# A change to a kernel

A Trainium2 kernel in Tile. Each change is traced through the code before it is run; then its result is given, and at the end why.

## The inputs

From the reference program:

~~~python
D_MODEL = 1024
BATCH = 1
SEQ = 256
DEPTH = 2
ROPE_THETA = 10000.0
NORM_EPS = 1e-6
Q_BLOCK = 128
NEG_INF = -1e30
FORCE_SCORE = 1e6
DA_HEADS = 4
DA_HEAD_DIM = 64
DA_V_DIM = 2 * DA_HEAD_DIM
SSM_HEADS = 8
SSM_HEAD_DIM = 64
SSM_D_INNER = SSM_HEADS * SSM_HEAD_DIM
SSM_GROUPS = 2
SSM_STATE = 128
SSM_CONV = 4
SSM_CHUNK = 256
SSM_CONV_CH = SSM_D_INNER + 2 * SSM_GROUPS * SSM_STATE
NSA_HEADS = 8
NSA_KV_GROUPS = 2
NSA_HEAD_DIM = 64
NSA_CMP_BLOCK = 32
NSA_CMP_STRIDE = 16
NSA_SEL_BLOCK = 64
NSA_TOP_N = 16
NSA_WINDOW = 512
NSA_KV = NSA_KV_GROUPS * NSA_HEAD_DIM
MLA_HEADS = 4
MLA_Q_RANK = 256
MLA_KV_RANK = 128
MLA_NOPE_DIM = 128
MLA_ROPE_DIM = 64
MLA_V_DIM = 128
D_FF = 2816
N_EXPERTS = 8
TOP_K = 2
EVEN_SPLITS = (DA_HEADS * 2 * DA_HEAD_DIM, DA_HEADS * 2 * DA_HEAD_DIM, DA_HEADS * DA_V_DIM,
               SSM_D_INNER, SSM_CONV_CH, SSM_HEADS)
EVEN_IN = sum(EVEN_SPLITS)
EVEN_MIX = DA_HEADS * DA_V_DIM + SSM_D_INNER
ODD_IN = sum(ODD_SPLITS)
~~~

The reference program's inputs, by name, type and shape:

~~~text
x: float32 [1, 256, 1024]
ev_norm_mix: float32 [1, 1024]
ev_w_in: float32 [1, 1024, 3080]
da_q_gain: float32 [1, 64]
da_k_gain: float32 [1, 64]
da_lambda: float32 [1, 4, 64]
da_subln_gain: float32 [1, 128]
ssm_conv_w: float32 [1, 4, 1024]
ssm_conv_b: float32 [1, 1024]
ssm_dt_bias: float32 [1, 8]
ssm_a_log: float32 [1, 8]
ssm_d: float32 [1, 8]
ssm_norm_gain: float32 [1, 512]
ev_w_out: float32 [1, 1024, 1024]
ev_norm_ffn: float32 [1, 1024]
ffn_w_gate: float32 [1, 1024, 2816]
ffn_w_up: float32 [1, 1024, 2816]
ffn_w_down: float32 [1, 2816, 1024]
od_norm_mix: float32 [1, 1024]
od_w_in: float32 [1, 1024, 1752]
nsa_q_gain: float32 [1, 64]
nsa_k_gain: float32 [1, 3, 64]
nsa_cmp_pos: float32 [1, 2, 32, 64]
nsa_cmp_w1: float32 [1, 2, 2048, 64]
nsa_cmp_w2: float32 [1, 2, 64, 64]
mla_cq_gain: float32 [1, 256]
mla_ckv_gain: float32 [1, 128]
mla_w_uq: float32 [1, 256, 768]
mla_w_ukv: float32 [1, 128, 1024]
mla_qn_gain: float32 [1, 128]
mla_qr_gain: float32 [1, 64]
mla_kn_gain: float32 [1, 128]
mla_kr_gain: float32 [1, 64]
od_w_out: float32 [1, 1024, 1024]
od_norm_ffn: float32 [1, 1024]
moe_router: float32 [1, 1024, 8]
moe_w_gate: float32 [1, 8, 1024, 2816]
moe_w_up: float32 [1, 8, 1024, 2816]
moe_w_down: float32 [1, 8, 2816, 1024]
~~~

## The kernel

This version passes the check below. Parts that the changes do not touch are left out, as marked.

~~~python
import math
from contextlib import ExitStack
import numpy as np
import concourse.bass as bass
import concourse.tile as tile
from concourse import mybir
from concourse._compat import with_exitstack
F32 = mybir.dt.float32
F32R = mybir.dt.float32r
I32 = mybir.dt.int32
U32 = mybir.dt.uint32
AF = mybir.ActivationFunctionType
OP = mybir.AluOpType
AX = mybir.AxisListType
PSUM = bass.MemoryType.PSUM
P = 128
EPS = 1e-6
NEG = -1e30
FC = 11
LAM0 = 0.8 - 0.6 * math.exp(-0.3 * 0)
CP = [("ident", 128), ("u3", 384), ("negm", 128), ("cc", 128), ("ss", 128)]
C0 = [("strict", 128), ("wdt", 64), ("gq", 64), ("gqs", 64), ("gk", 64), ("gks", 64),
      ("convw", 32), ("convb", 8), ("dtb", 8), ("alog", 8), ("dsk", 8), ("lam", 256),
      ("gsub", 128), ("gssd", 512), ("gffn0", 8)]
C1 = [("gmix1", 8), ("cc15", 64), ("ss15", 64), ("g32", 2), ("rep", 128), ("mskr", 4),
# ... lines 26 to 32 stand in the diff
        d[n] = (o, w)
        o += w
    return d, o
SPECS = {"cp": CP, "c0": C0, "c1": C1, "c2": C2}
OFF = {k: _offsets(v) for k, v in SPECS.items()}
LA = 3
RAW = 4
# ... lines 40 to 47 stand in the diff
class _Op:
    __slots__ = ("i", "alts", "preds", "succs", "allocs", "touch", "late", "start")
class Recorder:
    ENG = ("PE", "Activation", "DVE", "Pool", "SP")
    SAME, HOP, HOP_PE = 0.13, 0.14, 0.22
# ... lines 53 to 56 left out
    def __init__(self):
        self.on, self.late = False, 0
        self.rings, self.ring_of, self.held = {}, {}, {}
        self.reset()
    def reset(self):
        self.ops, self.wr, self.rd, self.first = [], {}, {}, {}
        self.fence, self.since = None, []
        self.when = {}
    def tile(self, pool, shape, dt, key, bufs, **kw):
        t = pool.tile(shape, dt, bufs=bufs, **kw)
        self.rings[key] = bufs
        self.ring_of[t.tensor.name] = key
        return t
    @staticmethod
    def region(ap):
        if ap.space == bass.MemoryType.DRAM:
            return None
        dims = ap.ap
        p0, f0 = divmod(ap.offset, dims[0][0])
        f1 = f0 + 1 + sum(s * (n - 1) for s, n in dims[1:])
        return ap.tensor.name, p0, p0 + dims[0][1], f0, f1, ap.space == PSUM
    def add(self, alts, outs, ins, table=None):
# ... lines 79 to 81 left out
        rr = [r for r in map(self.region, ins) if r is not None]
        ww = [r for r in map(self.region, outs) if r is not None]
        o.touch = {r[0] for r in rr + ww}
        o.start = max((t for r in rr for lo, hi, t in self.when.get(r[0], ()) if lo < r[4] and r[3] < hi), default=0.0)
        for n in o.touch:
            if n in self.ring_of and n not in self.wr and n not in self.held:
                o.allocs.append(n)
                self.first[n] = o.i
            elif n in self.first:
                o.preds.add(self.first[n])
            self.wr.setdefault(n, [])
            self.rd.setdefault(n, [])
        pe = alts[0][0] == "PE"
# ... lines 95 to 103 left out
        for r in rr:
            self.rd[r[0]].append((o.i, r, pe))
        for r in ww:
            self.wr[r[0]].append((o.i, r, pe))
        if table == "load":
            o.preds.update(self.since)
            self.since = []
            if self.fence is not None:
                o.preds.add(self.fence)
            self.fence = o.i
        elif table == "use":
            if self.fence is not None:
                o.preds.add(self.fence)
            self.since.append(o.i)
        self.ops.append(o)
    def hold(self, tiles):
        self.held.update({ap.tensor.name: True for ap in tiles if ap.tensor.name in self.ring_of})
    def flush(self, keep=(), busy={}):
        ops = self.ops
        for o in ops:
            for j in o.preds:
                ops[j].succs.append(o.i)
        keepn = {ap.tensor.name for ap in keep}
        self.held = {n: True for n in self.held if any(n in o.touch for o in ops)}
        tail = [0.0] * len(ops)
        for o in reversed(ops):
            tail[o.i] = min(a[1] for a in o.alts) + max((tail[j] + self.HOP for j in o.succs), default=0.0)
        best = None
        for alpha, *way, late, after in self.WAYS:
            give = (0.0, late, after, 4.0)
            span, log = self.run([tail[o.i] - alpha * o.i - give[o.late] for o in ops], keepn, busy, way)
            if best is None or span < best[0]:
                best = span, log
        for n in [n for n in self.held if n not in keepn]:
            del self.held[n]
        self.hold(keep)
        for _, _, alt in best[1]:
            alt[2]()
        self.span = best[0]
        self.reset()
    def hop(self, e, f):
        if e == f:
            return 0.0 if e in ("PE", "SP") else self.SAME
        return self.HOP_PE if "PE" in (e, f) else self.HOP
# ... lines 148 to 150 left out
    def run(self, prio, keepn, held_up, way):
# ... lines 152 to 154 left out
        for o in ops:
            for n in o.touch:
                left[n] = left.get(n, 0) + 1
            for n in o.allocs:
                order.setdefault(self.ring_of[n], []).append(n)
# ... lines 160 to 162 left out
        used = dict(live)
# ... lines 164 to 173 left out
        rank = {n: i for k in order for i, n in enumerate(order[k])}
        alive = {k: set() for k in {*order, *(self.ring_of[n] for n in self.held)}}
        def room(n):
# ... lines 177 to 253 left out
class Proxy:
    def __init__(self, rec, name, eng, cost):
        self.rec, self.name, self.eng, self.cost = rec, name, eng, cost
# ... lines 257 to 305 left out
def kernel_body(ctx: ExitStack, tc: tile.TileContext, a, out: bass.AP):
    nc = tc.nc
    rec = Recorder()
    T = Proxy(rec, "PE", nc.tensor, pe_cost)
    V = Proxy(rec, "DVE", nc.vector, dve_cost)
    S = Proxy(rec, "Activation", nc.scalar, act_cost)
# ... lines 312 to 316 left out
    smp = ctx.enter_context(tc.tile_pool(name="sm", bufs=1))
    wkp = ctx.enter_context(tc.tile_pool(name="wk", bufs=1))
    psp = ctx.enter_context(tc.tile_pool(name="ps", bufs=1, space=PSUM))
    class scope:
        def __init__(self, name):
            self.st = ExitStack()
            self.name, self.pool = name, self.st.enter_context(tc.tile_pool(name="act" + name, bufs=1))
# ... lines 324 to 327 left out
    def tw(n=512, np_=P, dt=F32):
        return rec.tile(wkp, [P, 512], dt, "tw", TW, name="tw")[:np_, :n]
    def pa():
        return rec.tile(psp, [P, 512], F32, "ps", 8, name="ps")
    def small(shape, name, bufs=None, dt=F32):
        bufs = bufs or (6 if name in ("rs_o1", "nm", "sums") else 4 if name[:2] in ("rs", "ss") else 2)
        return rec.tile(smp, shape, dt, "sm" + name, bufs, name=name)
    def gtile(shape, dt, name, bufs=1):
        return rec.tile(glob, shape, dt, "gl" + name, bufs, name=name)
    def resid():
        return gtile([P, 2048], F32, "xres", 2).rearrange("p (b d) -> p b d", b=2)
# ... lines 339 to 351 left out
        def f(n, lo=0, hi=None):
            o, w = OFF[pk][0][n]
            return packs[pk][:, o + lo:o + (w if hi is None else hi)]
        return f
    kp, k0, k1, k2 = kf("cp"), kf("c0"), kf("c1"), kf("c2")
    def fence(name):
        S.preload_act_table_set(name, table="load")
    def tact(out_, in_, func, **kw):
        return S.activation(out_, in_, func, table="use", **kw)
# ... lines 361 to 370 left out
    def flex(out_, in_, scale=None):
# ... lines 372 to 379 left out
    def load(src, t=None, pieces=1, n=2048):
        r = raw_tile() if t is None else t
        step = -(-n // pieces)
        for c in [0, 1024, 512, 1536] if pieces == 4 else range(0, n, step):
            dma(r[:, c:min(n, c + step)], src[:, c:min(n, c + step)])
        return r[:, :n]
# ... lines 386 to 393 left out
    def unit(src, n=2048):
        return split(load(src, n=n), n)
# ... lines 396 to 404 left out
    def mmx(o, l, r, start, stop):
        T.matmul(o, l, r, start=start, stop=stop, skip_group_check=True)
    def bc(ap, shape):
        return ap.to_broadcast(shape)
    def rstd(ss, n, dim, np_=P, out_=None):
        r = small([P, n], f"rs_r{n}")[:np_]
        tact(r, ss, AF.Ln, scale=1.0 / dim, bias=eps[:np_])
        tact(r, r, AF.Exp, scale=-0.5)
# ... lines 413 to 417 left out
        o = small([P, n], f"rs_o{n}")[:np_] if out_ is None else out_
        V.scalar_tensor_tensor(o, t, 1.5, r, op0=OP.add, op1=OP.mult)
        return o
    def norm_heads(src, nh, d, np_=P):
        ss = small([P, nh], f"ss{nh}")[:np_]
        sqv = tw(nh * d, np_).rearrange("p (h d) -> p h d", d=d)
        if nh == 1:
            S.activation(sqv, src, AF.Square, accum_out=ss)
        else:
            S.activation(sqv, src, AF.Square)
            V.reduce_sum(ss, sqv, axis=AX.X)
        r = rstd(ss, nh, d, np_)
        xnv = tw(nh * d, np_).rearrange("p (h d) -> p h d", d=d)
        either([xnv], [src, r],
               (V, [("tensor_tensor", (xnv, src, bc(r[:, :, None], [np_, nh, d]), OP.mult), {})]),
               (S, [("activation", (xnv[:, h], src[:, h], AF.Copy), {"scale": r[:, h:h + 1]}) for h in range(nh)]))
        return xnv
    def rope(xn, nh, tab, dst, np_=P):
        bv = tw(nh * 64, np_).rearrange("p (h d) -> p h d", d=64)
        V.tensor_tensor(bv[:, :, 0:32], xn[:, :, 32:64], bc(tab[:, 1, None, 0:32], [np_, nh, 32]), OP.mult)
        V.tensor_tensor(bv[:, :, 32:64], xn[:, :, 0:32], bc(tab[:, 1, None, 32:64], [np_, nh, 32]), OP.mult)
        V.tensor_tensor(dst, xn, bc(tab[:, 0, None, :], [np_, nh, 64]), OP.mult)
        V.tensor_tensor(dst, dst, bv, OP.add)
    def rope_table(g, gs, name, scale=None):
        t = at([P, 2, 2, 64], name) if isinstance(name, str) else name
        cc = kp("cc").rearrange("p (b d) -> p b d", b=2)
        ss = kp("ss").rearrange("p (b d) -> p b d", b=2)
        G.tensor_tensor(t[:, :, 0, :], cc, bc(g[:, None, :], [P, 2, 64]), OP.mult)
        G.tensor_tensor(t[:, :, 1, :], ss, bc(gs[:, None, :], [P, 2, 64]), OP.mult)
        if scale is not None:
            G.tensor_scalar(t, t, scale, None, op0=OP.mult)
        return t
    def block_rstd(x, b, out_=None):
        scr = tw().bitcast(mybir.dt.bfloat16)
        ss = small([P, 1], "ssx")
        S.activation(scr, x[:, b, :], AF.Square, accum_out=ss)
        return rstd(ss, 1, 1024, out_=out_)
    def feat_tiles():
        return (gtile([P, 8, 256], F32R, "fh"), gtile([P, 8, 256], F32R, "fl"))
    def split_gain(h, l, s, gain):
        flex(h, s, gain)
        V.scalar_tensor_tensor(l, s, gain, h.bitcast(F32), op0=OP.mult, op1=OP.subtract)
    def transposes(srcs, dst_ps):
        for i, s in enumerate(srcs):
            T.transpose(dst_ps[:, i * P:(i + 1) * P], s, ident)
    def feat_of(x, gain):
        h = feat_tiles()
        rs = [block_rstd(x, b) for b in range(2)]
        for kq in range(4):
            tp = pa()
            transposes([x[:, b, (2 * kq + i) * P:(2 * kq + i + 1) * P] for i in range(2) for b in range(2)], tp)
            for i in range(2):
                k = 2 * kq + i
                split_gain(h[0][:, k, :], h[1][:, k, :], tp[:, i * 256:(i + 1) * 256], gain[:, k:k + 1])
        return h, rs
    def proj_tok(h, units, n, evac):
        ps = [pa() for b in range(2)]
        for u, (wh, wl) in enumerate(units):
            for b in range(2):
                for kk in range(4):
                    k = 4 * u + kk
                    mm3(ps[b][:, :n], h[0][:, k, b * P:(b + 1) * P], h[1][:, k, b * P:(b + 1) * P],
                        wh[:, kk * n:(kk + 1) * n], wl[:, kk * n:(kk + 1) * n], k == 0, k == 7)
# ... lines 481 to 483 left out
        def f(b, ps):
            raw = tw().rearrange("p (h d) -> p h d", d=64)
            flex(raw.rearrange("p h d -> p (h d)"), ps, rx[b])
            xn = norm_heads(raw, 8, 64)
            rot = tw().rearrange("p (h d) -> p h d", d=64)
            rope(xn, 8, tab[:, b], rot)
            tp = pa()
            transposes([rot[:, 2 * i:2 * i + 2, :].rearrange("p h d -> p (h d)") for i in range(4)], tp)
            flex(dstT[:, :, b * P:(b + 1) * P], tp.rearrange("p (i t) -> p i t", i=4))
        return f
    def mask_add(ps):
        mmx(ps, identr, negmr, False, True)
    def softmax_exp(s2, pr, sums):
        n = s2.shape[1]
        nm = small([P, 2], "nm")
        V.tensor_reduce(nm[:, :n], s2, axis=AX.X, op=OP.max, negate=True)
        for c in range(n):
            tact(pr[:, c, :], s2[:, c, :], AF.Exp, bias=nm[:, c:c + 1], accum_out=sums[:, c:c + 1])
# ... lines 502 to 505 left out
        tp = pa()
# ... lines 507 to 510 left out
    class MixProj:
        def __init__(self, x, w, wrow):
            self.x, self.w, self.wrow = x, w, wrow
            self.mT = feat_tiles()
            self.o = resid()
        def feat(self, u, b, lo, src):
            mT, n = self.mT, src.shape[1] // P
            tp = pa()
            transposes([src[:, i * P:(i + 1) * P] for i in range(n)], tp)
            tv = tp[:, :n * P].rearrange("p (i t) -> p i t", i=n)
            ks = slice(4 * u + lo, 4 * u + lo + n)
            hh = mT[0][:, ks, b * P:(b + 1) * P]
            flex(hh, tv)
            V.tensor_tensor(mT[1][:, ks, b * P:(b + 1) * P], tv, hh.bitcast(F32), OP.subtract)
        def weights(self, u):
            return [unit(self.w[self.wrow + 2 * u + c]) for c in range(2)]
        def half(self, u, ws, b):
            mT = self.mT
            src = self.x if u else self.o
            for c, (wh, wl) in enumerate(ws):
                cs = slice(c * 512, (c + 1) * 512)
                ps = pa()
                for kk in range(4):
                    k = 4 * u + kk
                    mm3(ps, mT[0][:, k, b * P:(b + 1) * P], mT[1][:, k, b * P:(b + 1) * P],
# ... lines 536 to 543 stand in the diff
                if n == 2:
                    self.free += more[1]
                self.make()
            rec.late = 0
# ... lines 548 to 569 stand in the diff
            return u
    def ff_order(w, bases):
        ch = [w_ for b in bases for w_ in range(b, b + 3 * FC, 3)]
        o = []
        for i, c in enumerate(ch):
            o += [w[c], w[c + 1]]
            if i:
                o.append(w[ch[i - 1] + 2])
        return o + [w[ch[-1] + 2]]
    def ff_gu(st, xs, gu, u, ahead=True):
        wh, wl = st.next(ahead)
        for b in range(len(xs)):
            for kk in range(4):
                k = 4 * u + kk
                mm3(gu[b], xs[b][0][:, k, :], xs[b][1][:, k, :], wh[:, kk * 512:(kk + 1) * 512],
                    wl[:, kk * 512:(kk + 1) * 512], k == 0, k == 7)
    def ff_act(gu, scales, act=None):
        hs = []
        for b in range(len(gu)):
            si = tw(256)
            (act or tact)(si, gu[b][:, 0:256], AF.Silu, scale=scales[b])
            hh = tw(256)
            V.scalar_tensor_tensor(hh, gu[b][:, 256:512], scales[b], si, op0=OP.mult, op1=OP.mult)
            hs.append(hh)
        return hs
    def ff_tr(hs):
        n = 2 * len(hs) * P
        tp = pa()
        transposes([h[:, i * P:(i + 1) * P] for i in range(2) for h in hs], tp)
        th, tl = tw(n, dt=F32R), tw(n, dt=F32R)
        S.activation(th, tp[:, :n], AF.Copy)
        V.tensor_tensor(tl, tp[:, :n], th.bitcast(F32), OP.subtract)
        return th, tl
    def ff_dn(st, t, yps, first, last):
        wh, wl = st.next()
        nb = len(yps)
        order = [(b, i, hf) for b in range(nb) for i in range(2) for hf in range(2)]
        for b, i, hf in sorted(order, key=lambda o: o[2]) if last else order:
            rec.late = HALF if last and hf else 0
            sl = slice((i * nb + b) * P, (i * nb + b + 1) * P)
            ws = slice(i * 1024 + hf * 512, i * 1024 + (hf + 1) * 512)
            mm3(yps[b][hf], t[0][:, sl], t[1][:, sl], wh[:, ws], wl[:, ws], first and i == 0, last and i == 1)
    man = ExitStack()
    man.enter_context(tc.manual_schedule())
    rec.on = True
# ... lines 615 to 623 left out
    raw0 = [load(a["w0"][u], pieces=2) for u in range(2)]
# ... lines 625 to 631 left out
    for k in range(8):
        split_gain(hT[0][:, k, :], hT[1][:, k, :], xrv[:, k, :], gmix[:, k:k + 1])
    rx = [block_rstd(x0, b) for b in range(2)]
    rrow_ps = pa()
    for b in range(2):
        mmx(rrow_ps[:, b * P:(b + 1) * P], bc(rx[b], [P, P]), ident, True, True)
# ... lines 638 to 640 left out
    S.activation(dth, k0("wdt"), AF.Copy)
# ... lines 642 to 647 left out
    ea = small([P, 8], "ea", 1)
    tact(ea, k0("alog"), AF.Exp)
# ... lines 650 to 652 left out
    le = small([P, 2], "le")
    V.reduce_sum(le, lt, axis=AX.X)
    tact(le, le, AF.Exp)
    nlam = small([P, 1], "nlam", 1)
    V.tensor_tensor(nlam, le[:, 1:2], le[:, 0:1], OP.subtract)
    V.tensor_scalar(nlam, nlam, -LAM0, None, op0=OP.add)
    for g in range(2):
        ps = [pa() for i in range(2)]
        for u in range(2):
            wh, wl = split(raw0[u]) if g == 0 else unit(a["w0"][2 + u])
            for c in range(4):
                o = ps[c // 2][:, (c % 2) * 256:(c % 2) * 256 + 256]
                for kk in range(4):
                    k = 4 * u + kk
                    sl = slice(kk * 512 + c * P, kk * 512 + (c + 1) * P)
                    mmx(o, wh[:, sl], hT[0][:, k, :], k == 0 and c % 2 == 0, False)
                    mmx(o, wh[:, sl], hT[1][:, k, :], False, False)
                    mmx(o, wl[:, sl], hT[0][:, k, :], False, k == 7)
        if g == 0:
            fence(SILU)
        for c in range(4):
            j = 4 * g + c
            o = ps[c // 2][:, (c % 2) * 256:(c % 2) * 256 + 256]
            xb = tw(260)
            G.memset(xb[:, 0:4], 0.0)
            V.tensor_tensor(xb[:, 4:260], o, rrow, OP.mult)
            cv = tw(256)
            S.activation(cv, xb[:, 1:257], AF.Identity, scale=convw[:, j, 0:1], bias=k0("convb", j, j + 1))
            for w in range(1, 4):
                V.scalar_tensor_tensor(cv, xb[:, 1 + w:257 + w], convw[:, j, w:w + 1], cv, op0=OP.mult, op1=OP.add)
            tact(xbs[:, j, :], cv, AF.Silu)
# ... lines 684 to 702 left out
    tact(ab, ab, AF.Exp, scale=-1.0)
    d2 = small([P, 16], "sp_d")
    V.tensor_scalar(d2, ab, 2.0, None, op0=OP.add)
# ... lines 706 to 714 left out
    V.scalar_tensor_tensor(pl, pl, 1.0, s1, op0=OP.add, op1=OP.mult)
    V.tensor_scalar(d2, dtf, 0.0, None, op0=OP.max)
# ... lines 717 to 728 left out
        tp = pa()
# ... lines 730 to 732 left out
    yps = [pa() for b in range(2)]
    for h in range(8):
# ... lines 735 to 745 left out
        hs = slice(h * 64, (h + 1) * 64)
# ... lines 747 to 759 left out
    for b in range(2):
# ... lines 761 to 765 left out
        on = norm_heads(y.rearrange("p (g d) -> p g d", d=256), 2, 256)
# ... lines 767 to 774 left out
    for b in range(2):
        K = P * (b + 1)
        ops = pa()
        for hp_ in range(2):
# ... lines 779 to 805 left out
            on = norm_heads(ops[:, cs].rearrange("p (h d) -> p h d", d=P), 2, P)
# ... lines 807 to 815 left out
    xs = [(hT[0][:, :, b * P:(b + 1) * P], hT[1][:, :, b * P:(b + 1) * P]) for b in range(2)]
    st = Stream(ff_order(a["ffn"], [0]))
    hs, y4 = None, [[None] * 2] * 2
    for c in range(FC + 1):
        if c < FC:
            gu = [pa() for b in range(2)]
            ff_gu(st, xs, gu, 0)
        if c:
            tt_ = ff_tr(hs)
# ... lines 825 to 830 left out
        if c < FC:
            hs = ff_act(gu, rx1)
# ... lines 833 to 845 left out
    mo = scope("m")
# ... lines 847 to 854 left out
    used = [0, 0]
    def piece(i, n):
        lo, used[i] = used[i], used[i] + n
# ... lines 858 to 893 left out
        V.tensor_scalar(gt, gt, 1.0, None, op0=OP.add)
# ... lines 895 to 909 left out
        tp = pa()
# ... lines 911 to 920 left out
        tp = pa()
# ... lines 922 to 941 left out
        tp = pa()
# ... lines 943 to 947 left out
        tp = pa()
# ... lines 949 to 955 left out
        tp = pa()
# ... lines 957 to 975 left out
    tact(he, hz, AF.Exp, scale=-1.0)
    V.tensor_scalar(he, he, 1.0, None, op0=OP.add)
# ... lines 978 to 988 left out
    V.tensor_tensor(ckx, bc(ckr[:, None, :], [32, 2, 64]), bc(g32, [32, 2, 64]), OP.mult)
    cvx = tw(P, 32).rearrange("p (g d) -> p g d", g=2)
    V.tensor_tensor(cvx, bc(cps[1][0:32, None, 0:64], [32, 2, 64]), bc(g32, [32, 2, 64]), OP.mult)
    cxp = pa()
    T.transpose(cxp[:, 0:32], ckx.rearrange("p g d -> p (g d)"), ident[0:32, 0:32])
    mmx(cxp[:, 128:256], k1("rep")[0:32, :], cvx.rearrange("p g d -> p (g d)"), True, True)
# ... lines 995 to 997 left out
    V.tensor_tensor(cvb, bc(cxp[:, None, 128:256], [P, 4, P]), bc(k1("mskr")[:, :, None], [P, 4, P]), OP.mult)
    mixt = [[part(2, 512 * b, 512), part(1, 512 * b, 512)] for b in range(2)]
    for b in range(2):
# ... lines 1001 to 1004 left out
        for i in range(2):
            for c in range(2):
                h = 2 * i + c
                o = sp[c][:, i * 256:i * 256 + K]
                mmx(o, qnT[:, h, ts], knT[:, h, 0:K], i == 0, False)
                mmx(o, qrT[64 * c:64 * c + 64, i, ts], krT[64 * c:64 * c + 64, 0:K], False, False)
                mask_add(sp[c][:, i * 256 + b * P:i * 256 + K])
        sums = small([P, 2, 2], "sums4")
        for c in range(2):
# ... lines 1014 to 1016 left out
            for i in range(2):
                h = 2 * i + c
                for j in range(b + 1):
                    o = (i * (b + 1) + j) * P
                    mmx(ops[:, h * P:(h + 1) * P], pt[:, o:o + P], vm[:, j, h * P:(h + 1) * P], j == 0, j == b)
        sf = sums.rearrange("p i c -> p (i c)")
        V.reciprocal(sf, sf)
        V.tensor_tensor(mixt[b][1].rearrange("p (h d) -> p h d", d=P), ops.rearrange("p (h d) -> p h d", d=P),
                        bc(sf[:, :, None], [P, 4, P]), OP.mult)
# ... lines 1026 to 1032 left out
    for b in range(2):
# ... lines 1034 to 1038 left out
        for r in range(4):
            mmx(cp[:, r * 32:(r + 1) * 32], qT[:, r, ts], ckb, True, True)
        ce = tw(P)
        cev = ce.rearrange("p (h n) -> p h n", n=16)
        V.tensor_tensor(cev, cp[:, 0:P].rearrange("p (h n) -> p h n", n=16), bc(cneg[:, b, None, :], [P, 8, 16]), OP.add)
        cm = small([P, 8], "cm")
        V.reduce_max(cm, cev, axis=AX.X)
        V.tensor_tensor(cev, cev, bc(cm[:, :, None], [P, 8, 16]), OP.subtract)
        tact(ce, ce, AF.Exp)
        V.reduce_sum(cm, cev, axis=AX.X)
        V.reciprocal(cm, cm)
        V.tensor_tensor(cm, cm, gates[:, b, 0].rearrange("p r g -> p (r g)"), OP.mult)
        V.tensor_tensor(cev, cev, bc(cval[:, b, None, :], [P, 8, 16]), OP.mult)
        tp = pa()
# ... lines 1053 to 1056 left out
        mmx(oc, ct, cvb.rearrange("p r c -> p (r c)"), True, True)
        V.tensor_tensor(obv, oc.rearrange("p (h d) -> p h d", d=64), bc(cm[:, :, None], [P, 8, 64]), OP.mult)
        ops = [pa() for br in range(2)]
        sums = small([P, 4, 2, 2], "nsums")
        for r in range(4):
            sp = [pa() for g in range(2)]
            for br in range(2):
                for g in range(2):
                    mmx(sp[g][:, br * 256:br * 256 + K], qT[64 * g:64 * g + 64, r, ts], ksT[br][64 * g:64 * g + 64, 0:K],
                        br == 0, False)
            for g in range(2):
# ... lines 1068 to 1073 left out
                for br in range(2):
                    for j in range(b + 1):
                        o = (br * (b + 1) + j) * P
                        mmx(ops[br][:, cs], pt[:, o:o + P], vn[:, j, br * P + g * 64:br * P + g * 64 + 64], j == 0, j == b)
            fs = small([P, 2, 2], "nfs")
            V.reciprocal(fs, sums[:, r].rearrange("p g c -> p c g"))
            V.tensor_tensor(fs, fs, gates[:, b, 1:3, r, :], OP.mult)
            for br in range(2):
                for g in range(2):
                    oh_ = obv[:, 2 * r + g, :]
                    V.scalar_tensor_tensor(oh_, ops[br][:, (2 * r + g) * 64:(2 * r + g + 1) * 64], fs[:, br, g:g + 1], oh_,
                                           op0=OP.mult, op1=OP.add)
# ... lines 1086 to 1089 left out
    x3 = mp.o
    fence(EXPLN)
    u3r = tw(256, dt=F32R)
    G.tensor_copy(u3r, u3[:, 0:256])
    iota, rt = k2("iota"), k2("router").rearrange("p (k e) -> p k e", k=8)
    rg = tw(64).rearrange("p (k e) -> p k e", k=8)
    G.tensor_tensor(rg, rt, bc(k2("gf1k")[:, :, None], [P, 8, 8]), OP.mult)
# ... lines 1097 to 1102 stand in the diff
        lps = pa()
        for i in range(2):
            cs = slice(i * 512, (i + 1) * 512)
            tp = pa()
            transposes([x3[:, b, (4 * i + j) * P:(4 * i + j + 1) * P] for j in range(4)], tp)
            xt = tw()
            flex(xt, tp)
            for kk in range(4):
                T.matmul(lps[:, 0:8], xt[:, kk * P:(kk + 1) * P], rg[:, 4 * i + kk, :], start=i + kk == 0,
                         stop=i == 1 and kk == 3)
            flex(xnh[:, b, cs], x3[:, b, cs])
            V.tensor_tensor(xnl[:, b, cs], x3[:, b, cs], xnh[:, b, cs].bitcast(F32), OP.subtract)
        lg = small([P, 8], "lg")
        V.tensor_copy(lg, lps[:, 0:8])
        t8 = small([P, 8], "t8")
        V.max(out=t8, in_=lg)
        i8 = small([P, 8], "i8", dt=U32)
        V.max_index(out=i8, in_max=t8, in_values=lg)
        fi = small([P, 2], "fi")
        V.tensor_scalar(fi, i8[:, 0:2], 1.0, None, op0=OP.add)
        s1 = small([P, 8], "sel1")
        V.tensor_scalar(s1, iota[:, 0:8], fi[:, 0:1], None, op0=OP.is_equal)
        s2 = small([P, 8], "sel2")
        V.tensor_scalar(s2, iota[:, 0:8], fi[:, 1:2], None, op0=OP.is_equal)
        V.tensor_tensor(m[:, b, :], s1, s2, OP.add)
        rec.late = AFTER
        block_rstd(x3, b, rx3)
        d = small([P, 1], "d21")
        V.tensor_tensor(d, t8[:, 1:2], t8[:, 0:1], OP.subtract)
        e2 = small([P, 1], "e2")
        tact(e2, d, AF.Exp, scale=rx3)
        V.tensor_scalar(d, e2, 1.0, None, op0=OP.add)
        V.reciprocal(d, d)
        V.tensor_tensor(e2, e2, d, OP.mult)
        V.tensor_scalar(s2, s2, e2, None, op0=OP.mult)
        V.scalar_tensor_tensor(gate[:, b, :], s1, d, s2, op0=OP.mult, op1=OP.add)
        rec.late = 0
    pp, pm = pa(), pa()
    mf = m.rearrange("p b e -> p (b e)")
# ... lines 1142 to 1169 stand in the diff
            for b in range(2):
                mmx(sp[:, e:e + 1], ohs[:, b, e, :].bitcast(F32), rows[:, b:b + 1], b == 0, b == 1)
        V.tensor_copy(dst, sp[:, 0:n])
    def oht_of(oh0, oh1):
        tp = pa()
        transposes([oh0.bitcast(F32), oh1.bitcast(F32)], tp)
        t = tw(256, dt=F32R)
        V.tensor_copy(t, tp[:, 0:256])
        return t
    def y_split(yps):
        rec.late = 0
        y = [(tw(dt=F32R), tw(dt=F32R)) for i in range(2)]
        for i in range(2):
            rec.late = HALF if i else 0
            S.activation(y[i][0], yps[i], AF.Copy)
            V.tensor_tensor(y[i][1], yps[i], y[i][0].bitcast(F32), OP.subtract)
        return y
    def scatter(t, y, g, acc, store=False):
        for i in range(2):
            rec.late = HALF if i else 0
            cs = slice(i * 512, (i + 1) * 512)
            for b in range(2):
                sp = pa()
                T.matmul(sp, t[:, b * P:(b + 1) * P], y[i][0], start=True, stop=False)
                T.matmul(sp, t[:, b * P:(b + 1) * P], y[i][1], start=False, stop=True)
                V.scalar_tensor_tensor(acc[:, b, cs], sp, g(b), acc[:, b, cs], op0=OP.mult, op1=OP.add)
# ... lines 1196 to 1290 stand in the diff
    mo.close()
def pack(**inp):
    f = np.float32
    def bcast(v):
        v = np.asarray(v).reshape(1, -1)
        return np.broadcast_to(v, (P, v.shape[1]))
# ... lines 1297 to 1307 left out
    xb = win[:, 2048:3072]
    wdt = win[:, 3072:3080]
    wout = inp["ev_w_out"][0]
    def outunits(w):
        r = []
        for u in range(2):
            for c in range(2):
                r.append(w[u * 512:(u + 1) * 512, c * 512:(c + 1) * 512].reshape(4, P, 512).transpose(1, 0, 2)
                         .reshape(P, 2048))
        return np.stack(r)
    w0 = np.concatenate([cunits(xb[:, :512]), cunits(xb[:, 512:]), cunits(z), cunits(q), cunits(k), cunits(v),
                         outunits(wout)])
    def ffn_units(wg, wu, wd):
        r = np.empty((FC, 3, P, 2048), f)
        g = wg.reshape(2, 4, P, FC, 256)
        u = wu.reshape(2, 4, P, FC, 256)
        v4 = r[:, 0:2].reshape(FC, 2, P, 4, 512)
        v4[..., 0:256] = g.transpose(3, 0, 2, 1, 4)
        v4[..., 256:512] = u.transpose(3, 0, 2, 1, 4)
        r[:, 2] = wd.reshape(FC, 2, P, 1024).transpose(0, 2, 1, 3).reshape(FC, P, 2048)
        return r.reshape(FC * 3, P, 2048)
    ffn = ffn_units(inp["ffn_w_gate"][0], inp["ffn_w_up"][0], inp["ffn_w_down"][0])
    i = np.arange(P)
    tri = (i[:, None] <= i[None, :]).astype(f)
    one = np.ones((P, P), f)
    inv = f(1) / (10000.0 ** (np.arange(0, 64, 2, dtype=f) / f(64)).astype(np.float64)).astype(f)
# ... lines 1334 to 1338 left out
    cs = {
        "ident": np.eye(P, dtype=f), "u3": np.concatenate([tri, one, tri], 1),
        "strict": (i[None, :] < i[:, None]).astype(f),
        "negm": np.where(i[None, :] <= i[:, None], f(0), f(NEG)),
# ... lines 1343 to 1367 left out
    moe = np.stack([ffn_units(inp["moe_w_gate"][0, e], inp["moe_w_up"][0, e], inp["moe_w_down"][0, e])
                    for e in range(8)]).reshape(8 * FC * 3, P, 2048)
# ... lines 1370 to 1373 left out
    pos = inp["nsa_cmp_pos"][0].reshape(2, 16, P)
    pos = np.stack([pos[0, :8], pos[0, 8:], pos[1, :8], pos[1, 8:]], -1).transpose(1, 0, 2).reshape(P, 32)
# ... lines 1376 to 1378 left out
    cs.update({
        "gmix1": kmaj(inp["od_norm_mix"][0]), "iota": np.broadcast_to(i.astype(f) + f(1), (P, P)),
        "cc15": np.concatenate([cos, cos], 1)[endp], "ss15": np.concatenate([-sin, sin], 1)[endp],
        "g32": (np.arange(2)[None, :] == gi[:, None]).astype(f), "rep": rep,
        "mskr": (np.arange(4)[None, :] == (i // 32)[:, None]).astype(f),
        "cneg": np.where(valid, f(0), f(NEG)).reshape(P, 32), "cval": valid.astype(f).reshape(P, 32),
        "nq": bcast(inp["nsa_q_gain"][0]), "nqs": bcast(swap(inp["nsa_q_gain"][0])),
        "nk": bcast(nk), "nks": bcast(np.concatenate([swap(nk[j]) for j in range(3)])),
        "mqr": bcast(inp["mla_qr_gain"][0]), "mqrs": bcast(swap(inp["mla_qr_gain"][0])),
        "mkr": bcast(inp["mla_kr_gain"][0]), "mkrs": bcast(swap(inp["mla_kr_gain"][0])),
        "mqn": kmaj(inp["mla_qn_gain"][0]), "mkn": kmaj(inp["mla_kn_gain"][0]),
        "gcq": kmaj(inp["mla_cq_gain"][0]), "gckv": kmaj(inp["mla_ckv_gain"][0]),
# ... lines 1391 to 1396 stand in the diff
        for n, w in spec:
            assert d[n].shape == (P, w), (n, d[n].shape, w)
        return np.ascontiguousarray(np.concatenate([d[n] for n, _ in spec], 1).astype(f, copy=False))
    return {
        "xT": np.ascontiguousarray(x.T.reshape(8, P, 256).transpose(1, 0, 2).reshape(P, 2048)),
        "x": np.ascontiguousarray(x.reshape(2, P, 1024).transpose(1, 0, 2)),
        "gmix0": np.ascontiguousarray(kmaj(inp["ev_norm_mix"][0])),
        **{n: cat(sp) for n, sp in SPECS.items()}, "w0": w0, "ffn": ffn,
        "w1a": w1a, "w1": w1, "wuq": wuq, "wukv": wukv, "wc1": wc1.reshape(P, 2048), "moe": moe,
    }
# ... lines 1407 to 1413 stand in the diff
        args[name] = nc.dram_tensor(f"in_{name}_dram", v.shape, mybir.dt.from_np(v.dtype), kind="ExternalInput").ap()
    out = nc.dram_tensor("out_0_dram", (256, 1024), F32, kind="ExternalOutput").ap()
    with tile.TileContext(nc) as tc:
        kernel_body(tc, args, out)
    r = _run(nc, [arrays], core_ids=[0])
    return r.results[0]["out_0_dram"].reshape(1, 256, 1024)
~~~

## The check

Each version is built for the chip and then run in the instruction-level simulator with its race detector on. The run must end, and the outputs must be finite and agree with the reference within bounds. A version can fail by a data race, a semaphore race, a deadlock, NaN or inf, wrong values, a read of memory that it has not written, or a refusal by the build. The simulator fills memory that was never written with NaN and refuses most reads of bytes that still belong to an earlier tile. Tile gives a tile its slot at its first write; tiles of one tag take their slots in the order in which the code first writes them, while other ready work may be reordered; a deadlock over slots is found when the kernel is built.

## Change 1, to the kernel above

~~~diff
--- before.py
+++ after.py
@@ -26,7 +26,7 @@
       ("cneg", 32), ("cval", 32), ("nq", 64), ("nqs", 64), ("nk", 192), ("nks", 192),
       ("mqr", 64), ("mqrs", 64), ("mkr", 64), ("mkrs", 64), ("mqn", 1), ("mkn", 1),
       ("gcq", 2), ("gckv", 1), ("pos", 32), ("w2", 64)]
-C2 = [("iota", 128), ("router", 64), ("gf1k", 8)]
+C2 = [("iota", 128), ("router", 64), ("gf1k", 8), ("korder", 8), ("eid", 8), ("room", 8)]
 def _offsets(spec):
     o, d = 0, {}
     for n, w in spec:
@@ -40,8 +40,10 @@
 HL = 4
 TW = 12
 CH = 512
-LATER = 66
-XG = 33
+XG = 12
+BIG = 4
+HALFP = 64
+LAG = 3
 LATE, AFTER, HALF = 1, 2, 3
 EXPLN = "natural_log_exp_and_others"
 SILU = "silu_and_others"
@@ -536,8 +538,9 @@
                         wh[:, kk * 512:(kk + 1) * 512], wl[:, kk * 512:(kk + 1) * 512], kk == 0, kk == 3)
                 V.tensor_tensor(self.o[:, b, cs], src[:, b, cs], ps, OP.add)
     class Stream:
-        def __init__(self, srcs, more=((), ())):
-            self.srcs, self.raws, self.made, self.i, self.pause = srcs, [], [], 0, False
+        def __init__(self, srcs, more=((), ()), whole=None):
+            self.srcs, self.raws, self.made, self.i = srcs, [], [], 0
+            self.whole = whole or [False] * len(srcs)
             self.free, self.used = [(raw_tile, len(srcs))] * RAW + list(more[0]), []
             rec.late = LATE
             for n in range(LA + 1):
@@ -548,22 +551,32 @@
         def load(self):
             while self.free and len(self.raws) < len(self.srcs):
                 j = len(self.raws)
+                if rec.on and callable(self.srcs[j]):
+                    return
                 place, last = self.free.pop(0)
                 if j < last:
                     self.used.append((place, last))
-                    self.raws.append(load(self.srcs[j], place(), 4 if j >= len(self.srcs) - 3 else 1))
+                    src = self.srcs[j]
+                    self.raws.append(load(src() if callable(src) else src, place(), 4 if j >= len(self.srcs) - 3 else 1))
         def make(self):
             n = len(self.made)
             if n < len(self.srcs):
                 self.load()
+                if self.whole[n]:
+                    self.made.append(self.raws[n])
+                    return
                 self.made.append(split(self.raws[n]))
                 self.raws[n] = None
                 self.free.append(self.used[n])
                 self.load()
+        def done(self):
+            self.raws[self.i - 1] = None
+            self.free.append(self.used[self.i - 1])
+            self.load()
         def tiles(self):
-            return [t for m in self.made if m is not None for t in m] + [r for r in self.raws if r is not None]
+            return ([t for m in self.made if isinstance(m, tuple) for t in m] + [r for r in self.raws if r is not None])
         def next(self, ahead=True):
-            if self.i and ahead and not self.pause:
+            if self.i and ahead:
                 self.make()
             self.i += 1
             u, self.made[self.i - 1] = self.made[self.i - 1], None
@@ -1097,6 +1110,8 @@
     xnh, xnl = (mo([P, 2048], n, F32R).rearrange("p (b d) -> p b d", b=2) for n in ("xnh", "xnl"))
     m = mo([P, 2, 8], "m", F32R)
     gate, posm = (mo([P, 2, 8], n) for n in ("gate", "posm"))
+    gateo, poso, posx = (mo([P, 2, 8], n) for n in ("gateo", "poso", "posx"))
+    ids = mo([P, 8], "ids", I32)
     rows, slots = mo([P, 2], "rows"), mo([P, 8], "slots")
     for b in range(2):
         rx3 = rows[:, b:b + 1]
@@ -1142,28 +1157,65 @@
     mmx(pp[:, 0:16], u3r[:, 0:P], mf, True, False)
     mmx(pp[:, 8:16], u3r[:, P:256], m[:, 0, :], False, True)
     V.tensor_tensor(posm.rearrange("p b e -> p (b e)"), pp[:, 0:16], mf.bitcast(F32), OP.mult)
+    for b in range(2):
+        mmx(pm[:, 0:8], u3r[:, P:256], m[:, b, :], b == 0, b == 1)
+    eid, room = k2("eid"), k2("room")
+    grid = [P, 8, 8]
+    def rowed(t):
+        return bc(t[:, None, :], grid)
+    def columned(t):
+        return bc(t[:, :, None], grid)
+    def table(name):
+        return small([P, 64], name, 1).rearrange("p (i j) -> p i j", i=8)
+    key, rank = small([P, 8], "key", 1), small([P, 8], "rank", 1)
+    V.scalar_tensor_tensor(key, pm[:, 0:8], 8.0, k2("korder"), op0=OP.mult, op1=OP.add)
+    above, perm = table("above"), table("perm")
+    V.tensor_tensor(above, rowed(key), columned(key), OP.is_gt)
+    V.reduce_sum(rank, above, axis=AX.X)
+    V.tensor_tensor(perm, rowed(rank), columned(eid), OP.is_equal)
+    def ordered(dst, src):
+        t = table("ord")
+        V.tensor_tensor(t, perm, rowed(src), OP.mult)
+        V.reduce_sum(dst, t, axis=AX.X)
+    for b in range(2):
+        ordered(poso[:, b, :], posm[:, b, :])
+    idf = small([P, 8], "idf", 1)
+    ordered(idf, eid)
+    V.tensor_copy(ids, idf)
     rec.late = AFTER
     for b in range(2):
-        mmx(pm[:, 0:8], u3r[:, P:256], m[:, b, :], b == 0, b == 1)
-    most = small([P, 1], "most", 1)
-    V.reduce_max(most, pm[:, 0:8], axis=AX.X)
+        ordered(gateo[:, b, :], gate[:, b, :])
+    cnt, most = small([P, 8], "cnt", 1), small([P, 1], "most", 1)
+    ordered(cnt, pm[:, 0:8])
+    V.tensor_tensor(cnt, cnt, room, OP.add)
+    V.reduce_max(most, cnt, axis=AX.X)
     mosti = mo([P, 1], "mosti", I32)
     V.tensor_copy(mosti, most)
+    V.tensor_scalar(cnt, rank, BIG - 0.5, float(P - HALFP), op0=OP.is_gt, op1=OP.mult)
+    V.tensor_scalar(cnt, cnt, -float(P), None, op0=OP.add)
+    V.tensor_tensor(posx, posm, bc(cnt[:, None, :], [P, 2, 8]), OP.add)
     rec.late = 0
+    def one_hot(t, pos):
+        V.tensor_scalar(t, iota, pos, None, op0=OP.is_equal)
     def one_hots(p):
         t = tw(dt=F32R).rearrange("p (b e s) -> p b e s", b=2, e=2)
         for b in range(2):
-            for e in range(2):
-                V.tensor_scalar(t[:, b, e, :], iota, posm[:, b, 2 * p + e:2 * p + e + 1], None, op0=OP.is_equal)
+            one_hot(t[:, b, 0, :], (poso if p else posm)[:, b, p:p + 1])
+            V.tensor_scalar(t[:, b, 1, :].rearrange("p (i s) -> p i s", i=2), bc(iota[:, None, 0:HALFP], [P, 2, HALFP]),
+                            poso[:, b, BIG + p:BIG + p + 1], None, op0=OP.is_equal)
         return t
     oh = {0: one_hots(0)}
-    def gather(k, n, xg, ohs):
-        o = pa()[:, 0:n * P]
+    def gather(k, ohs, xb=None, xs=None):
+        lo, hi = 0 if xb else P, P + HALFP if xs is not None else P
+        o = pa()[:, lo:hi]
         for i, src in enumerate((xnh, xnl)):
             for b in range(2):
-                mmx(o, src[:, b, k * P:(k + 1) * P], ohs(b), i + b == 0, i + b == 2)
-        o = o.rearrange("p (e s) -> p e s", e=n)
-        split_gain(xg[0][:, k], xg[1][:, k], o, k2("gf1k", k, k + 1))
+                mmx(o, src[:, b, k * P:(k + 1) * P], ohs(b)[:, lo:hi], i + b == 0, i + b == 2)
+        gain = k2("gf1k", k, k + 1)
+        if xb:
+            split_gain(xb[0][:, k], xb[1][:, k], o[:, 0:P], gain)
+        if xs is not None:
+            S.activation(xs[:, k], o[:, P - lo:hi - lo], AF.Copy, scale=gain)
     def slot_scale(dst, ohs):
         sp, n = pa(), ohs.shape[2]
         for e in range(n):
@@ -1196,95 +1248,144 @@
                 if store:
                     dma(ov[:, b, cs], acc[:, b, cs])
         rec.late = 0
-    def pair_tiles(p):
-        if p % 2:
-            return tuple(mo([P, 2048], f"xg{i}", F32R).rearrange("p (k e s) -> p k e s", k=8, e=2) for i in range(2))
-        return tuple(gtile([P, 8, 2, P], F32R, n) for n in ("fh", "fl"))
+    def large_tile(p):
+        t = mo([P, 2, 8, P], "xg0", F32R) if p % 2 else gtile([P, 2, 8, P], F32R, "fh")
+        return t[:, 0], t[:, 1]
+    def small_tile():
+        return rec.tile(mo.pool, [P, 8, HALFP], F32, "mxs", 2, name="xs")
+    def sm_gu(xs, gu, u):
+        w = st.next()
+        for kk in range(4):
+            k = 4 * u + kk
+            wv = w[:, kk * 512:(kk + 1) * 512].rearrange("p (g f) -> p g f", g=2)
+            for i in range(2):
+                mmx(gu[i * HALFP:(i + 1) * HALFP, 0:256].rearrange("p (g f) -> p g f", g=2), xs[:, k],
+                    wv[:, :, i * P:(i + 1) * P], k == 0, k == 7)
+        st.done()
+    def sm_act(gu, scale):
+        si, hh = tw(P), tw(P)
+        tact(si, gu[:, 0:P], AF.Silu, scale=scale)
+        V.scalar_tensor_tensor(hh, gu[:, P:256], scale, si, op0=OP.mult, op1=OP.mult)
+        return hh
+    def sm_tr(hh):
+        tp = pa()
+        transposes([hh], tp)
+        t = tw(P)
+        S.activation(t, tp[:, 0:P], AF.Copy)
+        return t
+    def sm_dn(t, y, first, last):
+        w = st.next()
+        for hf in range(2):
+            for i in range(2):
+                mmx(y[hf][i * HALFP:(i + 1) * HALFP, :], t[:, i * HALFP:(i + 1) * HALFP],
+                    w[:, i * 1024 + hf * 512:i * 1024 + (hf + 1) * 512], first, last)
+        st.done()
     fence(SILU)
     def place(n):
+        if n == "fl":
+            return lambda: gtile([P, 2048], F32, n)
         return lambda: gtile([P, 2048], F32, n, 2) if n == "xres" else mo([P, 2048], n)
-    st = Stream(ff_order(a["moe"], [33 * e for e in range(8)]),
-                ([(place("xres"), 999), (place("xg0"), XG)], [(place("xg1"), XG), (place("more"), 999)]))
-    xg = {0: pair_tiles(0)}
+    items = []
+    for g in range(BIG * FC + LAG):
+        if g < BIG * FC:
+            items.append((False, *divmod(g, FC)))
+        if g >= LAG:
+            items.append((True, *divmod(g - LAG, FC)))
+    regs = {}
+    def source(r, j):
+        if r == 0:
+            return a["moe"][j]
+        def at_run():
+            if r not in regs:
+                regs[r] = nc.values_load(ids[0:1, r:r + 1], engines=[mybir.EngineType.SP], min_val=0, max_val=7)
+            return a["moe"][bass.ds(regs[r] * (3 * FC) + j, 1)].rearrange("u p c -> p (u c)")
+        return at_run
+    srcs, whole = [], []
+    for i in range(len(items) + 1):
+        for it, js in ((items[i] if i < len(items) else None, (0, 1)), (items[i - 1] if i else None, (2,))):
+            for j in js if it else ():
+                srcs.append(source(it[1] + (BIG if it[0] else 0), 3 * it[2] + j))
+                whole.append(it[0])
+    st = Stream(srcs, ([(place("xres"), 999), (place("xg0"), XG)],
+                       [(place("xg1"), 999), (place("more"), 999), (place("fl"), 999)]), whole)
+    xb, xs = {0: large_tile(0)}, {}
     for k in range(8):
-        gather(k, 2, xg[0], lambda b: oh[0][:, b])
+        gather(k, lambda b: oh[0][:, b].rearrange("p e s -> p (e s)"), xb[0])
     rec.late = AFTER
     slot_scale(slots[:, 0:2], oh[0])
     rec.late = 0
-    rec.flush([x3, oh[0], *xg[0], *st.tiles()])
+    rec.flush([x3, oh[0], *xb[0], *st.tiles()])
     rec.on = False
     at.close()
     ov = out.rearrange("(b p) d -> p b d", p=P)
-    hs, yps, old = None, None, None
-    N = 8 * FC
+    ys, ohts, hs, pend = {}, {}, {}, None
+    N = len(items)
     for i in range(N + 1):
-        e, c = divmod(i, FC)
-        if i == N - 1:
-            rec.on = True
-            rec.hold([x3, *hs, *yps[0], oht, *xg[3], *st.tiles()])
-            rec.when[st.made[-1][1].tensor.name] = [(0, 2048, 2.3)]
-            for j, r in enumerate([r for r in st.raws if r is not None]):
-                rec.when[r.tensor.name] = [(512 * q, 512 * q + 512, 1.0 + 2.9 * j - 0.725 * (3 - (0, 2, 1, 3)[q])) for q in range(4)]
-            while len(st.made) < len(st.srcs):
-                st.make()
-        if i < N:
-            x = xg[e // 2]
-            xs = [(x[0][:, :, e % 2, :], x[1][:, :, e % 2, :])]
-            gu = [pa()]
-            ff_gu(st, xs, gu, 0, i < LATER)
-        if i:
-            tt_ = ff_tr(hs)
-            if LATER <= i < N and not st.pause:
-                st.make()
-            st.pause = i >= N - 2
-        if i < N:
-            ff_gu(st, xs, gu, 1)
-            hs = ff_act(gu, [slots[:, e:e + 1]])
-        if i:
-            if (i - 1) % FC == 0:
-                yps = [[pa(), pa()]]
-            ff_dn(st, tt_, yps, (i - 1) % FC == 0, (i - 1) % FC == FC - 1)
-        if i and (i - 1) % FC == FC - 1:
-            old = (yps[0], oht, (i - 1) // FC)
-            ysp = y_split(yps[0])
-        elif old is not None:
-            scatter(old[1], ysp, lambda b, ee=old[2]: gate[:, b, ee:ee + 1], x3)
-            old = None
-        if c == 1 and i < N:
-            oht = oht_of(*(oh[e // 2][:, b, e % 2, :] for b in range(2)))
-        if e % 2 == 1 and e < 7 and c == 1:
-            oh[e // 2 + 1], xg[e // 2 + 1] = one_hots(e // 2 + 1), pair_tiles(e // 2 + 1)
-        if e % 2 == 1 and e < 7 and 2 <= c < 10:
-            p = e // 2 + 1
-            gather(c - 2, 2, xg[p], lambda b: oh[p][:, b])
-            if c == 2:
-                slot_scale(slots[:, 2 * p:2 * p + 2], oh[p])
-    scatter(old[1], ysp, lambda b: gate[:, b, 7:8], x3, store=True)
-    rec.flush([x3], {"PE": 2.3, "DVE": 2.3})
-    rec.on = False
+        it = items[i] if i < N else None
+        was = items[i - 1] if i else None
+        if it:
+            sm, p, c = it
+            gu = pa()
+            xsp = [(xb[p][0], xb[p][1])] if not sm else xs[p]
+            sm_gu(xsp, gu, 0) if sm else ff_gu(st, xsp, [gu], 0)
+        if was:
+            t = sm_tr(hs[was]) if was[0] else ff_tr(hs[was])
+        if it:
+            sm_gu(xsp, gu, 1) if sm else ff_gu(st, xsp, [gu], 1)
+            e = 2 * p + sm
+            hs[it] = sm_act(gu, slots[:, e:e + 1]) if sm else ff_act([gu], [slots[:, e:e + 1]])
+        if was:
+            wsm, wp, wc = was
+            if wc == 0:
+                ys[wsm] = [pa(), pa()]
+            (sm_dn if wsm else lambda t, y, *f: ff_dn(st, t, [y], *f))(t, ys[wsm], wc == 0, wc == FC - 1)
+        if pend:
+            scatter(*pend)
+            pend = None
+        if was and was[2] == FC - 1:
+            r = was[1] + (BIG if was[0] else 0)
+            pend = (ohts[was[0]], y_split(ys[was[0]]), lambda b, r=r: gateo[:, b, r:r + 1], x3, i == N)
+        if not it:
+            continue
+        if c == 1:
+            ohts[sm] = oht_of(*(oh[p][:, b, int(sm), :] for b in range(2)))
+        if sm:
+            continue
+        both = lambda b, q: oh[q][:, b].rearrange("p e s -> p (e s)")
+        if p == 0 and c < LAG:
+            if c == 0:
+                xs[0] = small_tile()
+            for k in range(c * 3, min(8, c * 3 + 3)):
+                gather(k, lambda b: both(b, 0), None, xs[0])
+        if p < BIG - 1 and c == 2:
+            oh[p + 1] = one_hots(p + 1)
+        if p < BIG - 1 and c >= LAG:
+            if c == LAG:
+                xb[p + 1], xs[p + 1] = large_tile(p + 1), small_tile()
+                slot_scale(slots[:, 2 * p + 2:2 * p + 4], oh[p + 1])
+            gather(c - LAG, lambda b: both(b, p + 1), xb[p + 1], xs[p + 1])
+    scatter(*pend)
     man.close()
     many = nc.values_load(mosti[0:1, 0:1], min_val=0, max_val=256)
     with tc.If(many > P):
         with tc.For_i(0, 8, 1) as ei:
             col = small([P, 2, 2], "col")
-            V.tensor_copy(col[:, 0, :], posm[:, :, bass.ds(ei, 1)].rearrange("p b e -> p (b e)"))
+            V.tensor_copy(col[:, 0, :], posx[:, :, bass.ds(ei, 1)].rearrange("p b e -> p (b e)"))
             V.tensor_copy(col[:, 1, :], gate[:, :, bass.ds(ei, 1)].rearrange("p b e -> p (b e)"))
-            V.tensor_scalar(col[:, 0, :], col[:, 0, :], -float(P), None, op0=OP.add)
             ohx = tw(256, dt=F32R).rearrange("p (b s) -> p b s", b=2)
             for b in range(2):
-                V.tensor_scalar(ohx[:, b, :], iota, col[:, 0, b:b + 1], None, op0=OP.is_equal)
-            xo = tuple(t[:, :, 0:1, :] for t in pair_tiles(1))
+                one_hot(ohx[:, b, :], col[:, 0, b:b + 1])
+            xo = large_tile(1)
             for k in range(8):
-                gather(k, 1, xo, lambda b: ohx[:, b, :])
+                gather(k, lambda b: ohx[:, b, :], xo)
             slot_scale(slots[:, 0:1], ohx[:, :, None, :])
             to = oht_of(ohx[:, 0, :], ohx[:, 1, :])
             yo = [[pa(), pa()]]
-            xs = [(xo[0][:, :, 0, :], xo[1][:, :, 0, :])]
             st = Stream([a["moe"][bass.ds(ei * (3 * FC) + j, 1)].rearrange("u p c -> p (u c)") for j in range(3 * FC)])
             for c in range(FC):
                 gu = [pa()]
-                ff_gu(st, xs, gu, 0)
-                ff_gu(st, xs, gu, 1)
+                ff_gu(st, [xo], gu, 0)
+                ff_gu(st, [xo], gu, 1)
                 ff_dn(st, ff_tr(ff_act(gu, [slots[:, 0:1]], S.activation)), yo, c == 0, c == FC - 1)
             scatter(to, y_split(yo[0]), lambda b: col[:, 1, b:b + 1], x3)
         dma(ov, x3)
@@ -1391,6 +1492,9 @@
         "pos": pos, "w2": inp["nsa_cmp_w2"][0].reshape(P, 64),
         "router": inp["moe_router"][0].reshape(8, P, 8).transpose(1, 0, 2).reshape(P, 64),
         "gf1k": kmaj(inp["od_norm_ffn"][0]),
+        "korder": np.broadcast_to(np.where(i[:8] == 0, f(8192), -i[:8].astype(f)), (P, 8)),
+        "eid": np.broadcast_to(i[:8].astype(f), (P, 8)),
+        "room": np.broadcast_to(np.where(i[:8] < BIG, f(0), f(P - HALFP)), (P, 8)),
     })
     d = cs
     def cat(spec):
@@ -1407,7 +1511,7 @@
 def kernel(**inputs):
     import concourse.bacc as _bacc
     from concourse.bass_utils import run_bass_kernel_spmd as _run
-    nc = _bacc.Bacc("TRN2", target_bir_lowering=False, num_devices=1)
+    nc = _bacc.Bacc("TRN2", target_bir_lowering=False, num_devices=1, dynamic_dma_scratch_size=1024)
     arrays, args = {}, {}
     for name, v in pack(**{k: np.asarray(v) for k, v in inputs.items()}).items():
         arrays[f"in_{name}_dram"] = v
~~~

### Trace

1. The hunks in order.
 - `C2` gains `korder`, `eid`, `room` (8 columns each); `pack` supplies all three under those names.
 - Constants: `LATER` goes, `XG` becomes 12, and `BIG`, `HALFP`, `LAG` arrive.
 - `Stream` gains callable sources, `whole` units and `done`; `pause` goes.
 - New tiles `gateo`, `poso`, `posx`, `ids`; ranking tables in the pool `sm`; a new `gather`.
 - `large_tile` on `fh`/`xg0`, `small_tile` (2 buffers), and the `sm_*` path; places `xg1`, `more`, `fl`.
 - The expert loop is interleaved and its final recorded stage removed; the `If` block uses `posx`; `dynamic_dma_scratch_size=1024`.

2. Ranking. `key` is 8·count plus 8192 for expert 0, or minus e for the others, so all keys are distinct. `above[i,j]` is key[j] > key[i], so the sum over j is the rank of expert i. `perm[i,j]` is rank[j] == i, and `ordered` gives dst[i] the source of the expert with rank i. Expert 0 always has rank 0, which agrees with `if r == 0: return a["moe"][j]` and with `posm` used when p is 0. `pm` is written by two matmuls before `key` reads it. Each instruction that reads it has only one PSUM input.

3. Overflow. Can a token be lost? Big ranks keep positions 1..128 and small ranks 1..64. `cnt` becomes -128, or 64-128 = -64 for rank > 3.5, so `posx` restarts at 1 right after the kept part. A non-routed 0 becomes negative and matches no iota, which starts at 1. `room` adds 64 to the small counts, so `many > P` is true when a small count exceeds 64. With expert 0 pinned, a rank of 4 or more can hold at most 512/4 = 128, within 64+128. Closed.

4. Stream, by hand. The free list starts with raw×4, xres, xg0. Make 0 loads j0–3 raw, j4 xres, j5 xg0, then splits j0 and loads j6. Make 1 loads j7. At n == 2 xg1, more and fl join: j8, j9, j10. Unit order is 0,1 | 2,3,dn | 5..7 | 8..10 | 11, and j11 is the first unit of small item (0,0), rank 4, hence callable: `if rec.on and callable(...)` returns before popping. Makes 2 and 3 return two raw places. So no register load falls in the recorded part.

5. Unrecorded part. At trip 0 the second `next` runs make 4: j11 and j12 take raw, j4 is split and j13 takes xres. At trip 1 make 5 splits j5, and xg0 is popped for j14; 14 < 12 is false, so it is dropped. Does this precede `large_tile(1)`? That comes at F(0,3), trip 3. Closed.

6. Whole units. `make` keeps the raw tile, `sm_gu` calls `next`, reads, then `done` frees `used[i-1]` in code after the matmuls. Could `raws[n]` be missing at a make? Eight places remain and `made` leads by about four, so it is loaded. Each load is issued after its place's last reader in program order, so SP waits only on earlier work.

7. Tag `tw`, 12 slots. Worst trip is T(p+1,0), just after T(p,10) made `y_split`: y 4, transposed one-hots 2, `oh` for p+1 and p+2 2, `th`/`tl` 2, then `si` and `hh` 2. The total is 12. Is the big `hh` of F(p+1,3) a thirteenth? Its only reader is the transpose in `ff_tr`, ahead of `si` and feeding `th`, so it is released first. The trip F(p+1,0) after the big split holds y 4, 2, `oh` 1, `t` 1, `si`/`hh` 2: 10. It fits, without spare.

8. Other tags. `xs[2]` is written at F(1,3); the last reader of `xs[0]` is T(0,10), the item just before. `xb[2]` on `fh` follows F(0,10). `xb[3]` on `xg0` follows F(1,10). `fl` is used only by the stream here. PSUM holds ys 4, gu 1, tp 1 and one gather or scatter bank, 7 of 8.

9. Small matmuls. Output rows 0–63 and 64–127 of one bank, each with `k == 0` as start. The Trainium skill's PSUM page says `first_mm` clears only the bank × quadrants written, so the two halves do not disturb each other. It also says different column tiles may use one bank. A start partition of 64 is an allowed column tile. Width 512 fp32 is one bank.

10. Small maths. `wv[:, :, i*P:(i+1)*P]` takes gate and up columns of f-half i, so row (i,s) holds slot s for half i. `sm_tr` gives [f, (i s)]; `sm_dn` multiplies half i by `w[:, i*1024+…]`. The rows of y are partial sums, and the one-hot has both 64-slot copies, so `scatter` adds the two halves. `slot_scale` fills both copies too. Correct.

11. Gather. With `xb` alone the range is 0..128; with both 0..192, and `o[:, P-lo:hi-lo]` is 128:192; with `xs` alone it is 0:64 of the slice. For p 0 the small gathers run k 0–2, 3–5, 6–7 at c 0..2, before T(0,0). Later c 3..10 gives k 0..7.

12. Scatter pairing. `pend` captures `ohts` at the last item; F is replaced at c == 1 of the next p, two items after the scatter's trip, and T likewise. The lambda binds r by default argument. At i == N store is True, and the final `scatter(*pend)` writes `out`.

13. Runtime expert index. `ids` is written by `tensor_copy` before the flush; values 0..7 give at most 7·33+32 = 263 of 264 units. How `values_load` acts inside `manual_schedule` is not in the printed lines. The smaller scratch frees about 15 KiB against 4 KiB of `xs` plus small tables, and the loads shown as `dma` with left-out engine are not seen to need it.

14. Forecast: no fault was met. The riskiest new access is the `tw` allocation with exactly 12 live tiles, closed by the transposes in `ff_tr(hs[was])` standing before `ff_act`/`sm_act`; next is the dynamic weight load, whose bounds close. A pass is expected.

Verdict before the run: it passes the check (chance of passing: 77 in 100).

### Result

The version passed the check. It also gave the right result on a Trainium2 chip.

## Why change 1 passed

A near version read memory that it had not written, or went out of bounds:

~~~text
RuntimeError: Attempt to read data for sbuf tensor ids_3288 (id: 739) accessed memory that's uninitialized
~~~

From that version to this one:

~~~diff
--- before.py
+++ after.py
@@ -552,4 +552,6 @@
             while self.free and len(self.raws) < len(self.srcs):
                 j = len(self.raws)
+                if rec.on and callable(self.srcs[j]):
+                    return
                 place, last = self.free.pop(0)
                 if j < last:
~~~

The version holds because no register load runs while the recorder is on. `V.tensor_copy(ids, idf)` goes through a `Proxy`; `flush` issues recorded work with `alt[2]()`. But `at_run` calls `nc.values_load(ids[0:1, r:r + 1], ...)` directly, so it is issued at the moment `load` reaches it.

While the `Stream` is built, make 0 starts j0 to j5 and then j6, make 1 starts j7, and make 2 starts j8 to j10 on the places added at `n == 2`. Splitting j2 then frees a raw place, and the next unit, j11, belongs to the first small item and is callable. The two added lines return before the pop and before `src()`. `rec.on = False` follows `rec.flush(...)`, so make 4 takes j11 at trip 0, after the copy to `ids` has been issued.

The near version lacks only those lines. Its `src()` at j11 reads `ids` ahead of the copy that still waits in the recorder, which fits the message "accessed memory that's uninitialized" on `ids_3288`. The rule comes from the code, namely deferred against direct issue, and the message confirms it. The body of `Proxy` is left out; `flush` shows the deferral.

The trace in hindsight. The forecast was right. Step 4 decided it: its count to j11 is correct, and it quotes the guard that returns before the pop.

It never says why a register load there would be fatal. Step 13 has the one false statement: "`ids` is written by `tensor_copy` before the flush". The copy is recorded before the flush and issued by it, through `alt[2]()`. Step 14 accordingly names the 12 `tw` slots as the riskiest access, although the near version broke on `ids`.

Step 13 left `values_load` under `manual_schedule` open and rested on left-out lines for the engine of `dma`. The result settles that this use builds and runs, and that the space and the slots suffice, on the chip as well. The other recounted numbers stand.

To carry over. When a kernel defers instructions in a recorder, check each new direct `nc.` call made while recording: it is issued ahead of recorded writes it reads unless a line postpones it past the flush.
